# A change to a kernel

A Trainium2 kernel in raw Bass. Each change is traced through the code before it is run; then its result is given, and at the end why.

## The inputs

From the reference program:

~~~python
D_MODEL = 1024
BATCH = 1
SEQ = 256
DEPTH = 4
CHUNK = 64
N_MIXERS = 3
N_LAYERS_A = (DEPTH + 2) // 3
N_LAYERS_B = (DEPTH + 1) // 3
N_LAYERS_C = DEPTH // 3
RMS_EPS = 1e-6
N_MOD = 6
D_FF = -(-8 * D_MODEL // (3 * 256)) * 256
M_D_INNER = 2 * D_MODEL
M_HEAD_DIM = 64
M_HEADS = M_D_INNER // M_HEAD_DIM
M_GROUPS = 8
M_D_STATE = 128
M_D_CONV = 4
M_CONV_DIM = M_D_INNER + 2 * M_GROUPS * M_D_STATE
M_D_IN_PROJ = M_D_INNER + M_CONV_DIM + M_HEADS
R_HEAD_DIM = 64
R_HEADS = D_MODEL // R_HEAD_DIM
R_DECAY_LORA = max(32, int(round(1.8 * D_MODEL ** 0.5 / 32)) * 32)
R_AAA_LORA = max(32, int(round(1.8 * D_MODEL ** 0.5 / 32)) * 32)
R_GATE_LORA = max(32, int(round(0.6 * D_MODEL ** 0.8 / 32)) * 32)
R_GN_EPS = 64e-5
F_HEAD_DIM = 64
F_HEADS = D_MODEL // F_HEAD_DIM
Q_BLOCK = 128
kernel_name = 'hybrid_ssd_rwkv7_fox_adaln_trunk'
~~~

The reference program's inputs, by name, type and shape:

~~~text
x: float32 [1, 256, 1024]
c: float32 [1, 1024]
ada_w: float32 [4, 1024, 6144]
ada_b: float32 [4, 6144]
norm1_w: float32 [4, 1024]
norm2_w: float32 [4, 1024]
ffn_w1: float32 [4, 1024, 2816]
ffn_w3: float32 [4, 1024, 2816]
ffn_w2: float32 [4, 2816, 1024]
m_in_w: float32 [2, 1024, 6176]
m_conv_w: float32 [2, 4, 4096]
m_conv_b: float32 [2, 4096]
m_dt_bias: float32 [2, 32]
m_A_log: float32 [2, 32]
m_D: float32 [2, 32]
m_norm_w: float32 [2, 2048]
m_out_w: float32 [2, 2048, 1024]
r_mix: float32 [1, 6, 1024]
r_w_rkv: float32 [1, 3, 1024, 1024]
r_w0: float32 [1, 1024]
r_w1: float32 [1, 1024, 64]
r_w2: float32 [1, 64, 1024]
r_a0: float32 [1, 1024]
r_a1: float32 [1, 1024, 64]
r_a2: float32 [1, 64, 1024]
r_g1: float32 [1, 1024, 160]
r_g2: float32 [1, 160, 1024]
r_k_k: float32 [1, 1024]
r_k_a: float32 [1, 1024]
r_r_k: float32 [1, 16, 64]
r_lnx_w: float32 [1, 1024]
r_lnx_b: float32 [1, 1024]
r_out_w: float32 [1, 1024, 1024]
f_qkvf_w: float32 [1, 1024, 3088]
f_fgate_b: float32 [1, 16]
f_q_norm_w: float32 [1, 64]
f_k_norm_w: float32 [1, 64]
f_out_w: float32 [1, 1024, 1024]
~~~

## The kernel

This version passes the check below. Parts that the changes do not touch are left out, as marked.

~~~python
from contextlib import ExitStack
import math
import numpy as np
import concourse.bass as bass
from concourse import mybir
ALU = mybir.AluOpType
ACT = mybir.ActivationFunctionType
AX = mybir.AxisListType
F32 = mybir.dt.float32
F32R = mybir.dt.float32r
P = 128
D = 1024
S = 256
# ... lines 14 to 16 left out
NB = 512
# ... lines 18 to 20 left out
M_KT = M_IN // P
M_XBC = 4096
M_G = 8
# ... lines 24 to 36 left out
UNITS = 5
NADA = 24
EARLY = 4
WOVEN = 4
REFILL = (5, 9, 13, 17, 21, 26)
BEFORE_SUMS = max(EARLY + 1, WOVEN + 2)
# ... lines 43 to 69 left out
def trunk(nc, t, out):
    with ExitStack() as ctx:
        def sb(name, shape):
            return ctx.enter_context(nc.sbuf_tensor(name, shape, F32))
        def sem(name):
            return ctx.enter_context(nc.semaphore(name))
# ... lines 76 to 90 left out
        ones = sb("ones", [P, P])
        halves = sb("halves", [P, P])
        upto = sb("upto", [P, 384])
        after = sb("after", [P, P])
# ... lines 95 to 105 left out
        epsc = sb("epsc", [P, 3])
# ... lines 107 to 130 left out
        psum_dve = [ctx.enter_context(nc.psum_tensor(f"psum_dve{i}", [P, NB], F32)) for i in range(2)]
# ... lines 132 to 145 left out
        gx = carve(13312, 3, NB)
        ada = carve(ARENA - 6144, 6, D)
        xbcT = carve(0, 32, S)
        xd = carve(8192, TT, M_IN)
        sqz = carve(8192, M_KT, S)
        scT = carve(12288, M_G, 384)
        dec = carve(15744, 6, 384)
        def decay_place(h):
            return (h + 2) % 6
        m_pieces = part("m_pieces", 18048, TT, 96)
        m_rows = part("m_rows", 18112, 384)
        m_narrow = carve(8192, S)[0:M_H, :]
        f_narrow = carve(10240, S)[0:M_H, :]
        zs = carve(15360, 2, NB)
        rsm = carve(16512, 2, S)
        dtv = carve(18560, 5, TT, M_H)
        fqk = carve(0, 2, KD, S)
        fv = carve(4096, TT, D)
        fsq = carve(8192, 2, NB)
        frs = carve(9216, 2, NB)
        flg = carve(10240, 6, 384)
        fpT = carve(12544, 4, 384)
        fst = carve(14080, 4, 2, R_H)
        ffv = carve(14208, 5, TT, R_H)
        f_pieces = part("f_pieces", 16640, TT, 96)
        f_rows = part("f_rows", 16832, 384)
        A8 = [carve(2048 * i, KD, S) for i in range(8)]
        r_dx, r_xsA, r_xsB, r_s, r_a, r_r, r_k, r_v = A8
        def unsplit(name, off, *shape):
            return nc.alloc_sbuf_tensor_at(name, [P, *shape], F32, offset=w_base + 4 * off)
        NE = 2 * R_H
        r_before, r_P = (unsplit(nm, 2048 * i, NE, CH) for i, nm in enumerate(("r_before", "r_P")))
        r_upto = carve(2048, NE, CH)
        r_KU = unsplit("r_KU", 4096, NE, 2, CH)
        r_Z = carve(16384, NE, CH)
        r_N, r_Arb, r_X = (carve(18432 + 2048 * i, NE, CH) for i in range(3))
        r_GH = arena[:, 18432:24576].rearrange("p (a e d) -> p e a d", a=3, e=NE)[:, :, 0:3:2, :]
        r_wgate = carve(16384, KD, S)
        r_key_query = arena[:, 6144:14336].rearrange("p (a x) -> p a x", a=2)
        r_T = {c: carve(24576 + 512 * (c - 1), KD, HD) for c in (1, 2)}
        r_St = {c: carve(6144 + 512 * (c - 1), KD, HD) for c in (1, 2, 3)}
        r_F1 = carve(7680, KD, HD)
        r_hid = carve(18432, 3, S)
        r_vt = hT[:, :, :].rearrange("p a b -> p (a b)").rearrange("p (t d) -> p t d", t=TT)
        r_bt = arena[:, 0:2048].rearrange("p (t d) -> p t d", t=TT)
        r_kt = arena[:, 4096:6144].rearrange("p (t d) -> p t d", t=TT)
        r_xsR, r_xsG = r_v, carve(21504, KD, S)
        r_raw, r_E = unsplit("r_raw", 4096, KD, S), unsplit("r_E", 6144, KD, S)
        r_gate = r_a
        r_hgS = sb("r_hgS", [P, 2, S])
        r_F2 = r_hgS[:, :, :].rearrange("p a (k d) -> p (a k) d", d=HD)
        part_rows = sb("part_rows", [P, S])
        act_full, act_free = sem("act_bank_full"), sem("act_bank_free")
# ... lines 199 to 204 stand in the diff
        ada_used, unit_used = sem("ada_slot_used"), sem("unit_used")
        hi_ready, split_ready = sem("unit_hi_ready"), sem("unit_split_ready")
        h_hi_ready, h_split, g_hi_ready, g_split = sem("h_hi_ready"), sem("h_split"), sem("g_hi_ready"), sem("g_split")
        ident_ready = sem("identity_ready")
        wn_split = sem("narrow_weight_split")
        vcol_ready = sem("vectors_ready")
        consts, vec_landed, x_landed, row_landed = sem("consts"), sem("vectors_landed"), sem("x_landed"), sem("rows_landed")
        first_tap = sem("conv_first_tap")
        masks_ready, nbias_landed = sem("masks_ready"), sem("narrow_bias_landed")
        selectors_ready, pieces_ready = sem("selectors_ready"), sem("sum_pieces_ready")
        c_landed, qkw_landed, d_landed, dskip_ready = sem("c_landed"), sem("qk_norm_landed"), sem("d_skip_landed"), sem("d_skip_ready")
        cond_ready, seventh_ready = sem("cond_ready"), sem("seventh_tile_updated")
        mod_ready = [sem(f"mod_ready{i}") for i in range(2)]
        pair_added = sem("square_pair_added")
        nsq_ready, rstd_ready, t_ready, h_ready = sem("norm_squares_ready"), sem("rstd_ready"), sem("scaled_ready"), sem("h_ready")
        rows_act, rows_dve = sem("rows_from_act"), sem("rows_from_dve")
        wdt_landed = sem("narrow_weight_landed")
        dt_e, decay_ready = sem("dt_e"), sem("decay_rates_ready")
        xbc_silu, a_ready, gmat_ready = sem("xbc_silu"), sem("log_decay_ready"), sem("gmat_ready")
        z_ready, yz_ready, sq_ready, rs_ready, yn_ready = (sem("z_ready"), sem("yz_ready"), sem("sq_ready"),
                                                          sem("rs_ready"), sem("yn_ready"))
        yn_done = sem("yn_done")
        f_sq, f_rs, f_qk = sem("fox_sq"), sem("fox_rs"), sem("fox_qk_ready")
        f_max, f_exp, f_norm = sem("fox_max"), sem("fox_exp"), sem("fox_pair_normed")
        f_out_hi = sem("fox_result_hi")
        xs_ready, xk_ready, k_scaled = sem("rwkv_xs_ready"), sem("rwkv_key_input_ready"), sem("rwkv_key_scaled")
        r_v2a, r_a2v = sem("rwkv_dve_to_act"), sem("rwkv_act_to_dve")
        r_v2p, r_a2p, inverse_ready = sem("rwkv_dve_to_pe"), sem("rwkv_act_to_pe"), sem("rwkv_first_inverse_ready")
        out_landed = sem("out_landed")
        r_gated = sem("rwkv_result_gated")
        gate_weighted = sem("rwkv_gate_weighted")
        ry_hi_ready, ry_split = sem("rwkv_y_hi_ready"), sem("rwkv_y_split")
        block = ctx.enter_context(nc.Block())
        loads, key_of = [], {}
        def add(key, *parts):
            key_of[key] = len(loads)
            loads.append(parts)
        def slot(n):
            return ring[:, n % RING, :]
        def rows(w, n0, nn):
            return w[:, n0:n0 + nn].rearrange("(k p) n -> p k n", p=P)
        unit_of, n_units = {}, [0]
        def split(key, *parts):
            add(key, *parts)
            unit_of[key_of[key]] = n_units[0]
            n_units[0] += 2
        def load_ada(l, i):
            m, k = divmod(i, 4)
            add(("ada", l, i), (slice(0, SLOT), t["ada_w"][l][256 * k:256 * k + 256, m * D:(m + 1) * D].rearrange(
                "(k p) n -> p k n", p=P), P, D))
        def load_cols(how, key, w, n0):
            how(key, (slice(0, SLOT), rows(w, n0, 256), P, 256))
        def load_down(how, key, w, i):
# ... lines 258 to 335 left out
        def _(pe):
            jobs = {"act": 0, "dve": 0, "aux": 0}
            def open_bank(who):
                n = jobs[who]
                if n >= 2:
                    pe.wait_ge(act_free if who == "act" else dve_free, n - 1)
                return (psum_act if who == "act" else psum_dve)[n % 2]
            def close_bank(who, last):
                jobs[who] += 1
                last.then_inc(act_full if who == "act" else dve_full, 1)
                return jobs[who]
            def open_two(who):
                n = jobs[who]
# ... lines 349 to 354 left out
                banks = psum_act if who == "act" else psum_dve
                return banks[n % 2], banks[(n + 1) % 2]
            def close_two(who, first, second):
                jobs[who] += 2
# ... lines 359 to 361 left out
                return jobs[who]
            def open_aux():
                n = jobs["aux"]
# ... lines 365 to 367 left out
            def close_aux(last):
                jobs["aux"] += 1
                last.then_inc(aux_full, 1)
                return jobs["aux"]
            def note(name):
                mark[name] = (jobs["act"], jobs["dve"])
            def read_out(who, n):
                pe.wait_ge(act_free if who == "act" else dve_free, n)
            def all_read_out():
                if jobs["act"]:
                    pe.wait_ge(act_free, jobs["act"])
                if jobs["dve"]:
                    pe.wait_ge(dve_free, jobs["dve"])
            def mm(o, l, r, start=True, stop=True):
                return nc.tensor.matmul(o, l, r, start=start, stop=stop, skip_group_check=True)
# ... lines 383 to 391 left out
            def freed(key, who):
                release[key_of[key]] = ({"act": act_full, "dve": dve_full}[who], jobs[who])
# ... lines 394 to 407 left out
            def bank_read(who):
                unit_release.append(({"act": act_full, "dve": dve_full}[who], jobs[who]))
# ... lines 410 to 459 left out
            def first_tiles(who, narrow=False, more=None):
                bn = None
                if narrow and who == "act":
                    if jobs["act"]:
                        pe.wait_ge(act_free, jobs["act"])
                    bn, b = psum_act[jobs["act"] % 2], psum_act[(jobs["act"] + 1) % 2]
# ... lines 466 to 514 left out
            def narrow(part, copied, heads):
                read_out("act", copied)
# ... lines 517 to 520 left out
            def reduce_part(l, m):
# ... lines 522 to 524 left out
                for k in range(KD):
                    last = mm(b[:, k:k + 1], v[:, k * P:(k + 1) * P], ones[:, 0:1])
                close_bank("dve", last)
            def part_as_rows(l, m):
# ... lines 529 to 531 left out
                for j in range(4):
                    last = mm(b[32 * j:32 * j + 32, 0:S], ones[:, 0:32], v[:, j * S:(j + 1) * S])
                count["rows copied"] = close_bank("act", last)
            def rows_as_columns():
                read_out("act", count["rows copied"])
# ... lines 537 to 557 left out
            def norm(l, which):
                bank = []
                def pair(j):
# ... lines 561 to 565 left out
                    for k in (2 * j,) if added else (2 * j, 2 * j + 1):
                        if not added:
                            pe.wait_ge(nsq_ready, 5 * norms[0] + (j + 1 if j < 3 else k - 2))
                        last = mm(bank[0][:, 0:S], ones[:, :], nsq[:, k, :], k == 0, k == KD - 1)
# ... lines 570 to 604 left out
            def mamba(o):
                pe.wait_ge(wn_split, 1 if o == 0 else 3)
                note(("conv", o))
                for i in range(16):
                    two_tiles("dve") if i else first_tiles("dve", narrow=True)
                    if i == 1:
                        narrow(m_narrow, jobs["act"], M_H)
# ... lines 612 to 615 left out
                def weave(steps):
                    for at in range(place["step"], place["step"] + steps):
# ... lines 618 to 621 left out
                        last = mm3(psum_acc[g][:, u * S:(u + 1) * S], (w_h[:, k, :], w_l[:, k, :]), h_parts(k), k == 0, k == KD - 1)
                        if k == KD - 1 and u == 0:
                            unit_read(last)
                        elif k == KD - 1:
                            last.then_inc(woven_full, 1)
                            unit_release.append((woven_full, WOVEN * o + g + 1))
                    place["step"] += steps
                weave(12)
                pe.wait_ge(xbc_silu, 16 * o + 8)
                def score(g):
                    b = open_bank("act")
                    mm(b[:, 0:256], xbcT[:, 16 + g, 0:P], xbcT[:, 24 + g, :])
                    close_bank("act", mm(b[:, 256:384], xbcT[:, 16 + g, P:S], xbcT[:, 24 + g, P:S]))
                for j in range(8):
                    b = open_bank("dve")
                    for tt in range(TT):
                        for u in range(2):
                            last = tr(b[:, (2 * tt + u) * P:(2 * tt + u + 1) * P], xbcT[:, 2 * j + u, tt * P:(tt + 1) * P])
                    close_bank("dve", last)
                    if j == 1:
                        running_sums(dtv[:, 4], M_H, 1 if o == 0 else 3)
                        pe.wait_ge(xbc_silu, 16 * o + 16)
                    if j >= 2:
                        score(j - 2)
                    if j == 5:
                        rows_at = sum_rows(m_pieces, 1 + o * 2)
                    weave(2)
                for g in (6, 7):
                    score(g)
                    weave(2)
                note(("head", o))
                for h in range(M_H + 4):
                    if h < M_H:
                        if h == 0:
                            pe.wait_ge(selectors_ready, 3)
                            read_out("dve", rows_at)
                        b = open_bank("act")
                        this = sel_r[0:96, h:h + 1].broadcast_to([96, P])
                        mm(b[:, 0:384], this, m_rows[0:96, :], True, False)
                        close_bank("act", mm(on_diagonals(b), neg_r[:, :], repeated(ident_r), False, True))
                        weave(1)
                    if h >= 4 and h % 2 == 0:
                        p = (h - 4) // 2
                        pe.wait_ge(gmat_ready, M_H // 2 * o + p + 1)
                        b = open_bank("dve")
                        for tt in range(TT):
                            for q in range(2):
                                hh, oo = 2 * p + q, slice(HD * q, HD * q + HD)
                                last = mm(b[oo, tt * P:256], xd[:, tt, hh * HD:(hh + 1) * HD], dec[:, decay_place(hh), 256 * tt:256 + 128 * tt], tt == 0, tt == 1)
                        close_bank("dve", last)
                note(("z", o))
                def square_sums(g):
                    pe.wait_ge(sq_ready, M_G * o + g + 1)
# ... lines 675 to 680 stand in the diff
                    if o == 0:
                        reduced_at(k, {at: (0, m) for at, m in MIXER_REDUCED.items()})
                    pe.wait_ge(yn_ready, M_G * o + k // 2 + 1)
# ... lines 684 to 695 stand in the diff
                note("fox")
                def head_sums(j):
                    pe.wait_ge(f_sq, j + 1)
                    b = open_bank("dve")
                    close_bank("dve", mm(b[:, :], halves[:, :], fsq[:, j % 2, :]))
                for i in range(8):
                    if i == 0:
                        copied = jobs["act"] + 1
                        first_tiles("act", narrow=True)
                    else:
                        two_tiles("act")
                    if i == 1:
                        narrow(f_narrow, copied, R_H)
                    if i == 6:
                        running_sums(ffv[:, 3], R_H, 2)
                    if i:
                        head_sums(i - 1)
                head_sums(7)
                value_job = {}
                def value_steps(n0, n1):
                    if n0 == 0:
                        value_job["bank"] = open_bank("dve")
                        value_job["first"] = count["unit"] % UNITS
                        for u in range(2):
                            next_unit()
                    b, first = value_job["bank"], value_job["first"]
                    def unit_pair(w, k):
                        at = w[:, first, k * P:(k + 1) * P]
                        return bass.AP(w, at.offset, [[UNITS * UNIT, P], [((first + 1) % UNITS - first) * UNIT, 2], [1, P]])
                    for n in range(n0, n1):
                        tt, k = n // KD, n % KD
                        last = mm3(b[:, tt * 256:(tt + 1) * 256], h_parts(k, slice(tt * P, (tt + 1) * P)),
                                   (unit_pair(w_hi, k), unit_pair(w_lo, k)), k == 0, k == KD - 1)
                    if n1 == TT * KD:
                        close_bank("dve", last)
                        bank_read("dve")
                        bank_read("dve")
                for i in range(3):
                    value_steps(0, TT * KD)
                    if i == 0:
                        pe.wait_ge(pieces_ready, 2)
                        b = open_bank("act")
                        for tt in range(TT):
                            last = tr(b[0:96, tt * P:(tt + 1) * P], f_pieces[:, tt, :].bitcast(F32))
                        rows_at = close_bank("act", last)
                note("foxhead")
                pe.wait_ge(f_qk, 8)
                pe.wait_ge(acc_free, 4 * count["down"])
                pe.wait_ge(aux_free, jobs["aux"])
                pe.wait_ge(selectors_ready, 3)
                read_out("act", rows_at)
                mark["foxaux"] = jobs["aux"]
                pair_out = {}
                def heads(p):
# ... lines 750 to 773 left out
                    if p >= 3:
                        read_out("act", mark["foxhead"][0] + 2 * (p - 3) + 2)
# ... lines 776 to 784 left out
                def ready(k):
                    if k in (1, 2):
                        heads(R_H // 2 + k)
                    read_out("dve", pair_out[k])
                down(("fout",), KD, lambda k: (o_hi[:, k, :], o_lo[:, k, :]), norm(2, 1), ready)
            def rwkv():
# ... lines 791 to 800 left out
                release[key_of["rkv", 1, 0]] = (dve_full, jobs["dve"] - 1)
                release[key_of["rkv", 1, 1]] = (dve_full, jobs["dve"])
# ... lines 803 to 825 left out
                for j in range(4):
# ... lines 827 to 835 left out
                    read_out("act", mark["rwkv"][0] + 2)
# ... lines 837 to 889 left out
                def both(pair, lh):
                    n = jobs["aux"]
# ... lines 892 to 907 left out
                def product(lv, pair):
                    if lv == 1:
                        read_out("act", N_read[pair])
# ... lines 911 to 926 left out
                def grow(lv, pair):
                    read_out("dve", P_read[pair])
                    read_out("act", X_read[pair])
# ... lines 930 to 1000 left out
                mark["solved"] = jobs["dve"]
                solved = jobs["act"]
                gate_pair(3)
                freed(("g2",), "act")
                read_out("act", solved)
                read_out("dve", jobs["dve"])
# ... lines 1007 to 1023 left out
                first = jobs["aux"] + 1
# ... lines 1025 to 1036 left out
                read_out("dve", turned)
# ... lines 1038 to 1044 left out
                shifted = jobs["dve"]
# ... lines 1046 to 1053 left out
                read_out("dve", shifted - 1)
                close_two("dve", *outer(open_two("dve"), (1, 2)))
                pe.wait_ge(aux_free, third)
                read_out("dve", shifted)
                close_aux(outer((open_aux(),), (3,))[0])
                note("gn")
                read_out("dve", jobs["dve"])
                pe.wait_ge(aux_free, jobs["aux"])
# ... lines 1062 to 1064 left out
                def square_sums(j):
                    pe.wait_ge(r_a2p, 4 + j + 1)
                    b = open_bank("act")
                    close_bank("act", mm(b[:, :], halves[:, :], arena[:, NB * j:NB * (j + 1)]))
                head_sums(0)
                head_sums(1)
                square_sums(0)
                head_sums(2)
                square_sums(1)
                head_sums(3)
                square_sums(2)
                def result_ready(k):
                    if k == 2:
                        square_sums(3)
# ... lines 1079 to 1115 left out
        def _(dve):
# ... lines 1117 to 1119 left out
            def tell(ins, s=dve_step, hold=True):
                counts[s.name] = counts.get(s.name, 0) + 1
                ins.then_inc(s, 1)
                if hold:
                    dve.wait_ge(s, counts[s.name])
            def take():
                dve.wait_ge(dve_full, job[0] + 1)
                return psum_dve[job[0] % 2]
            def give(ins):
                job[0] += 1
                ins.then_inc(dve_free, 1)
                dve.wait_ge(dve_free, job[0])
# ... lines 1132 to 1145 left out
            def adaln(l, i, first=0, count=4):
# ... lines 1147 to 1149 left out
                for quarter in range(first, first + count):
# ... lines 1151 to 1154 left out
                    raw, scale = slot(n)[:, k * D + hf * NB:k * D + (hf + 1) * NB], col("c", 2 * k4 + k)
                    if k4 == 0 and k == 0:
                        ins = V.tensor_scalar(o, raw, scale, None, ALU.mult)
                    else:
                        ins = V.scalar_tensor_tensor(out=o, in0=raw, scalar=scale, in1=o, op0=ALU.mult, op1=ALU.add)
# ... lines 1160 to 1170 left out
            def stream(until):
                if not rwkv_done[0]:
                    until = min(until, before_rwkv)
                while at["load"] < len(loads):
                    n = at["load"]
                    if n in unit_of:
                        while at["unit"] < unit_of[n] + 2:
                            u = at["unit"]
                            if u >= until:
                                return
                            dve.wait_ge(hi_ready, u + 1)
                            raw = unit_view(n, u - unit_of[n])
                            o = w_lo[:, u % UNITS, :]
                            hi = w_hi[:, u % UNITS, :].bitcast(F32)
                            if len(raw.shape) == 3:
                                o, hi = (v.rearrange("p (k c) -> p k c", k=KD) for v in (o, hi))
                            tell(V.tensor_tensor(o, raw, hi, ALU.subtract), split_ready, hold=False)
                            at["unit"] += 1
                        release[n] = (split_ready, unit_of[n] + 2)
                    elif keys[n][0] == "ada":
                        if u_next(n) >= until:
                            return
                        adaln(*keys[n][1:], at["quarter"], 4 - at["quarter"])
                        at["quarter"] = 0
                    at["load"] += 1
# ... lines 1196 to 1216 left out
            def reduced_part(l, m, turned=True):
                def pairs(v):
                    return v.rearrange("p (j h) -> p j h", h=2)
                bias = pairs(col("ada_b", 48 * l + 8 * m, KD))
                b = take()
                sums = b[:, 0:S].rearrange("p (h j r) -> p j h r", h=2, j=4)[:, :, :, 0] if turned else pairs(b[:, 0:KD])
                if m in (2, 5):
                    give(V.scalar_tensor_tensor(out=pairs(gate[:, m // 5, :]), in0=sums, scalar=1.0, in1=bias,
                                                op0=ALU.add, op1=ALU.add))
                    return
                which, scale = divmod(m, 3)
                v = mcol[:, 16 * which + 8 * scale:16 * which + 8 * scale + 8]
                give(V.tensor_tensor(pairs(v), sums, bias, ALU.add))
                if scale:
# ... lines 1231 to 1283 left out
            def ffn(l):
                f0 = first_unit("up", l, 0, 0)
# ... lines 1286 to 1289 left out
                stream(f0 + UNITS)
                for i in range(KF // 2):
                    stream(f0 + 4 * i + 2 + UNITS)
# ... lines 1293 to 1305 left out
            def mamba(o):
                f0 = first_unit("xbc", o, 0)
                stream(f0 + UNITS)
# ... lines 1309 to 1312 left out
                for j in range(16):
                    stream(f0 + 2 * j + UNITS)
                    b = take()
                    dve.wait_ge(first_tap, 32 * o + 2 * j + 2)
                    for tap in range(1, 4):
                        sft = 3 - (3 - tap)
                        for u in range(2):
                            c = 2 * j + u
                            w = col("m_conv_w", o * 128 + (3 - tap) * 32 + c)
                            ins = V.scalar_tensor_tensor(out=xbcT[:, c, sft:S], in0=b[:, u * S:(u + 1) * S - sft], scalar=w,
                                                         in1=xbcT[:, c, sft:S], op0=ALU.mult, op1=ALU.add)
                            give(ins) if (tap == 3 and u == 1) else tell(ins)
                if o == 0:
                    dve.wait_ge(qkw_landed, 16 * 4)
                    tell(V.tensor_scalar(qkw[:, 0:1], qkw[:, 0:1], HD ** -0.5, None, ALU.mult))
                dve.wait_ge(dt_e, o + 1 if o == 0 else 3)
                if o == 0:
                    dve.wait_ge(decay_ready, 1)
                tell(V.scalar_tensor_tensor(out=dtv[:, 3], in0=dtv[:, 0], scalar=0.0, in1=dtv[:, 2], op0=ALU.max, op1=ALU.add))
                tell(V.scalar_tensor_tensor(out=dtv[:, 4], in0=dtv[:, 3], scalar=-1.0,
                                            in1=rowb[:, 64 + o * 32:96 + o * 32].unsqueeze(1).broadcast_to([P, TT, M_H]),
                                            op0=ALU.mult, op1=ALU.mult), a_ready)
                for j in range(8):
                    b = take()
                    for tt in range(TT):
                        ins = V.tensor_tensor(xd[:, tt, 256 * j:256 * j + 256].rearrange("p (h d) -> p h d", h=4),
                                              b[:, tt * 256:(tt + 1) * 256].rearrange("p (h d) -> p h d", h=4),
                                              dtv[:, 3, tt, 4 * j:4 * j + 4].unsqueeze(2).broadcast_to([P, 4, HD]), ALU.mult)
                        give(ins) if tt else tell(ins)
                    if j == 1:
                        sum_pieces(dtv[:, 0], dtv[:, 2], m_pieces, M_H, (-1.0, 1.0), dtv[:, 1])
                    if j == 5:
                        sum_rows(m_rows)
                    if j == 4:
                        stream(f0 + 36)
                    if j >= 4 and o == 0:
                        quarters(1)
                    if j == 7:
                        stream(f0 + 37)
                a0 = mark[("head", o)][0]
                def pair_out(p):
                    b = take()
                    give(V.scalar_tensor_tensor(out=xbcT[:, p, :], in0=xbcT[:, p, :], scalar=dskip[:, o, p:p + 1],
                                                in1=b[:, 0:256], op0=ALU.mult, op1=ALU.add))
                for h in range(0, M_H, 2):
                    if h >= 4:
                        pair_out((h - 4) // 2)
                    dve.wait_ge(act_free, a0 + h + 2)
                    v = dec[:, decay_place(h):decay_place(h) + 2, :]
                    tell(V.tensor_tensor(v, v, scT[:, h // 4, :].unsqueeze(1).broadcast_to([P, 2, 384]), ALU.mult), gmat_ready)
                    if o == 0 and h % 8 != 4:
                        quarters(2 if h % 8 == 6 else 1)
                    for r in REFILL:
                        if r in (h, h + 1):
                            stream(f0 + 32 + UNITS + 1 + REFILL.index(r))
# ... lines 1368 to 1374 stand in the diff
                        dve.wait_ge(woven_read, WOVEN * o + g + 1)
                    else:
                        dve.wait_ge(act_free, mark[("zdone", o, g)][0])
                    tell(V.tensor_tensor(flat(xbcT[:, 2 * g:2 * g + 2, :]), flat(xbcT[:, 2 * g:2 * g + 2, :]), zs[:, g % 2, :], ALU.mult), yz_ready)
                def normed(g):
                    dve.wait_ge(rs_ready, M_G * o + g + 1)
                    for u in range(2):
                        c = 2 * g + u
                        tell(V.scalar_tensor_tensor(out=xbcT[:, c, :], in0=xbcT[:, c, :], scalar=col("m_norm_w", o * 16 + c),
                                                    in1=rsm[:, g % 2, :], op0=ALU.mult, op1=ALU.mult), yn_done if u else dve_step)
                    v = slice(2 * g, 2 * g + 2)
                    tell(V.tensor_copy(flat(y_hi[:, v, :]), flat(xbcT[:, v, :])))
                    tell(V.tensor_tensor(flat(y_lo[:, v, :]), flat(xbcT[:, v, :]), flat(y_hi[:, v, :]).bitcast(F32), ALU.subtract), yn_ready)
                m0 = first_unit("mout", o, 0)
                for g in range(BEFORE_SUMS):
                    gated(g)
                for g in range(BEFORE_SUMS - EARLY):
                    normed(g)
                for g in range(BEFORE_SUMS, M_G):
                    normed(g - EARLY)
                    gated(g)
                stream(m0 + UNITS)
                for g in range(EARLY, M_G):
                    normed(g)
                    stream(m0 + UNITS + g - EARLY)
                for k, m in MIXER_REDUCED.items() if o == 0 else ():
                    stream(m0 + min(k + 1, M_KT - 3) + UNITS)
                    reduced_part(0, m)
                stream(m0 + M_KT + UNITS - 3)
            def fox():
                f0 = first_unit("qkv", 0)
                stream(f0 + UNITS)
                tell(V.memset(f_pieces[:, :, :].bitcast(F32), 0.0))
                def scaled(i):
                    dve.wait_ge(f_rs, i + 1)
                    m, j = i // 4, i % 4
                    v = flat(fqk[:, m, 2 * j:2 * j + 2, :])
                    tell(V.scalar_tensor_tensor(out=v, in0=v, scalar=qkw[:, m:m + 1], in1=frs[:, i % 2, :], op0=ALU.mult, op1=ALU.mult), f_qk)
                for i in range(8):
                    stream(f0 + 2 * i + 2 + UNITS)
                    if i == 4:
                        dve.wait_ge(dt_e, 2)
                        tell(V.scalar_tensor_tensor(out=ffv[:, 3], in0=ffv[:, 0], scalar=0.0, in1=ffv[:, 2], op0=ALU.min, op1=ALU.subtract), a_ready)
                    if i == 5:
                        sum_pieces(ffv[:, 0], ffv[:, 2], f_pieces, R_H, (1.0, -1.0))
                    b = take()
                    give(V.tensor_copy(frs[:, i % 2, :], b[:, :]))
                    if i:
                        scaled(i - 1)
                def values_out(i):
                    b = take()
                    give(V.tensor_copy(fv[:, :, 256 * i:256 * i + 256], b[:, :].rearrange("p (t d) -> p t d", t=TT)))
                for i in range(3):
                    stream(f0 + 16 + 2 * i + UNITS)
# ... lines 1429 to 1433 left out
                for p in range(R_H // 2 + 4):
# ... lines 1435 to 1456 left out
                    if p >= R_H // 2:
                        stream(f0 + 26 + min(p - R_H // 2, 2))
# ... lines 1459 to 1676 left out
        def _(act):
# ... lines 1678 to 1680 left out
            def tell(ins, s=act_step, hold=True):
                counts[s.name] = counts.get(s.name, 0) + 1
                ins.then_inc(s, 1)
                if hold:
                    act.wait_ge(s, counts[s.name])
            def take():
                act.wait_ge(act_full, job[0] + 1)
                return psum_act[job[0] % 2]
            def give(ins):
                job[0] += 1
                ins.then_inc(act_free, 1)
                act.wait_ge(act_free, job[0])
# ... lines 1693 to 1699 left out
            def stream(until):
                if not rwkv_done[0]:
                    until = min(until, before_rwkv)
                while at[0] < min(until, n_units[0]):
                    u = at[0]
                    n = split_loads[u // 2]
                    if u % 2 == 0:
                        act.wait_ge(landed[n % RING], arrive_at[n])
                    if u >= UNITS:
                        act.wait_ge(*unit_release[u - UNITS])
                    o = w_hi[:, u % UNITS, :]
                    raw = unit_view(n, u % 2)
                    if len(raw.shape) == 3:
                        o = o.rearrange("p (k c) -> p k c", k=KD)
                    tell(A(o, raw, ACT.Copy), hi_ready)
                    at[0] += 1
# ... lines 1716 to 1718 left out
            def norm(l, which):
# ... lines 1720 to 1730 left out
                give(A(rstd[:, :], b[:, 0:S], ACT.Ln, scale=1.0 / D, bias=epsc[:, 0:1]))
                tell(A(rstd[:, :], rstd[:, :], ACT.Exp, scale=-0.5), rstd_ready)
# ... lines 1733 to 1735 left out
                for k in range(KD):
                    act.wait_ge(t_ready, KD * norms[0] + k + 1)
                    shift = mcol[:, 16 * which + k:16 * which + k + 1]
                    if (l, which) == (1, 0):
                        tell(A(hT[:, k, :], hT[:, k, :], ACT.Identity, bias=shift), h_ready, hold=False)
                    else:
                        tell(A(h_hi2[which][:, k, :], hT[:, k, :], ACT.Identity, bias=shift), h_hi_ready, hold=False)
                norms[0] += 1
            def ffn(l):
                f0 = first_unit("up", l, 0, 0)
# ... lines 1746 to 1748 left out
                for i in range(KF // 2):
                    stream(f0 + 4 * i + UNITS)
# ... lines 1751 to 1754 left out
                    stream(f0 + 4 * i + 2 + UNITS)
# ... lines 1756 to 1766 left out
            def log1p_exp(v, heads):
                b = take()
                give(A(v[:, 0], b[:, 0:TT * heads].rearrange("p (t h) -> p t h", t=TT), ACT.Copy))
                tell(A(v[:, 1], v[:, 0], ACT.Abs))
                tell(A(v[:, 2], v[:, 1], ACT.Exp, scale=-1.0))
                tell(A(v[:, 2], v[:, 2], ACT.Ln, bias=epsc[:, 2:3]), dt_e)
            def mamba(o):
                f0 = first_unit("xbc", o, 0)
                stream(f0 + UNITS)
                b = take()
                if o == 0:
                    act.wait_ge(nbias_landed, 32)
                give(A(m_narrow, b[0:M_H, 0:S], ACT.Identity, bias=nbias[0:M_H, o:o + 1]))
                def time_steps():
                    log1p_exp(dtv, M_H)
                    if o == 0:
                        act.wait_ge(row_landed, 16 * N_ROWS)
                        tell(A(rowb[:, 64:128], rowb[:, 64:128], ACT.Exp), decay_ready)
                d0 = mark[("conv", o)][1]
                def bank_of(j):
                    return d0 + j
                def first_taps(j):
                    act.wait_ge(dve_full, bank_of(j) + 1)
                    b = psum_dve[bank_of(j) % 2]
                    for u in range(2):
                        c = 2 * j + u
                        tell(A(xbcT[:, c, :], b[:, u * S:(u + 1) * S], ACT.Identity, scale=col("m_conv_w", o * 128 + 96 + c),
                               bias=col("m_conv_b", o * 32 + c)), first_tap)
                def silu(j):
                    act.wait_ge(dve_free, bank_of(j) + 1)
                    v = flat(xbcT[:, 2 * j:2 * j + 2, :])
                    tell(A(v, v, ACT.Silu), xbc_silu)
                for j in range(16):
                    stream(f0 + 2 * j + UNITS)
                    first_taps(j)
                    if j == 3:
                        time_steps()
                    if 3 < j < 6:
                        silu(2 * j - 8)
                        silu(2 * j - 7)
                    if j > 5:
                        silu(j - 2)
                stream(f0 + 32 + UNITS)
                silu(14)
                silu(15)
                log_exp_table()
                for g in range(M_G):
                    b = take()
                    give(A(scT[:, g, :], b[:, 0:384], ACT.Copy))
                for h in range(M_H):
                    b = take()
                    if h == 0:
                        act.wait_ge(pieces_ready, 1 + o * 2)
                    if h >= 6 and h % 2 == 0:
                        act.wait_ge(dve_full, mark[("head", o)][1] + (h - 6) // 2 + 1)
                    tell(A(dec[:, decay_place(h), 0:256], b[:, 0:256], ACT.Exp, bias=dtv[:, 1, 0, h:h + 1]))
# ... lines 1823 to 1828 stand in the diff
                        act.wait_ge(dve_full, mark[("head", o)][1] + M_H // 2 - 1)
                    if g >= 2:
                        act.wait_ge(yz_ready, M_G * o + g - 1)
                    if g < WOVEN:
                        act.wait_ge(woven_full, WOVEN * o + g + 1)
                        tell(A(zs[:, g % 2, :], psum_acc[g][:, :], ACT.Silu), woven_read)
                    else:
                        b = take()
                        give(A(zs[:, g % 2, :], b[:, :], ACT.Silu))
                def squares(g):
# ... lines 1839 to 1848 stand in the diff
                    gated(g)
                    if g:
                        squares(g - 1)
                log_exp_table()
                for g in range(EARLY):
                    inv_rms(g)
                squares(BEFORE_SUMS - 1)
                for g in range(BEFORE_SUMS, M_G):
                    gated(g)
                    squares(g)
                log_exp_table()
                stream(m0 + UNITS)
                for g in range(EARLY, M_G):
                    inv_rms(g)
                    stream(m0 + UNITS + g - EARLY)
                for k in MIXER_REDUCED if o == 0 else ():
                    stream(m0 + k + UNITS - 1)
                    rows_out()
                stream(m0 + M_KT + UNITS - 2)
            def fox():
                f0 = first_unit("qkv", 0)
                stream(f0 + UNITS)
                b = take()
                give(A(f_narrow[0:R_H, :], b[0:R_H, 0:S], ACT.Identity, bias=nbias[0:R_H, 2:3]))
                def project(i):
                    b = take()
                    m, j = i // 4, i % 4
                    tell(A(fsq[:, i % 2, :], b[:, :], ACT.Square), f_sq)
                    give(A(flat(fqk[:, m, 2 * j:2 * j + 2, :]), b[:, :], ACT.Copy))
                def inv_rms(i):
                    act.wait_ge(dve_free, mark["fox"][1] + i + 1 + (i >= 5))
                    tell(A(frs[:, i % 2, :], frs[:, i % 2, :], ACT.Ln, scale=1.0 / HD, bias=epsc[:, 0:1]))
                    tell(A(frs[:, i % 2, :], frs[:, i % 2, :], ACT.Exp, scale=-0.5), f_rs)
                for i in range(8):
                    stream(f0 + 2 * i + UNITS)
                    project(i)
                    if i == 1:
                        log1p_exp(ffv, R_H)
                    stream(f0 + 2 * i + 2 + UNITS)
                    if i:
                        inv_rms(i - 1)
                inv_rms(7)
                b = take()
                tell(A(f_rows[0:96, P:384], b[0:96, 0:S], ACT.Copy))
                give(A(f_rows[0:96, 0:P], b[0:96, 0:P], ACT.Copy))
                stream(f0 + 20 + UNITS)
                d0 = mark["foxhead"][1] + 1
                x0 = mark["foxaux"]
                for p in range(R_H // 2 + 3):
                    if p < R_H // 2:
                        for h in (2 * p, 2 * p + 1):
                            act.wait_ge(f_max, h + 1)
                            b = psum_acc[(x0 + h) % 4]
                            tell(A(flg[:, h % 6, 0:P], b[:, 0:P], ACT.Exp, bias=fst[:, 1, 0, h:h + 1], accum_out=fst[:, 2, 0, h:h + 1]))
                            ins = A(flg[:, h % 6, P:384], b[:, P:384], ACT.Exp, bias=fst[:, 1, 1, h:h + 1], accum_out=fst[:, 2, 1, h:h + 1])
# ... lines 1904 to 1910 left out
                    if p == R_H // 2 - 2:
                        stream(f0 + 26)
                    if p == R_H // 2 + 2:
                        stream(f0 + 24 + UNITS + 1)
                    if p >= 3:
                        act.wait_ge(dve_full, d0 + p - 2)
                        tell(A(o_hi[:, p - 3, :], psum_dve[(d0 + p - 3) % 2][:, 0:256], ACT.Copy), f_out_hi)
                    if p == R_H // 2:
                        stream(f0 + 28)
                stream(first_unit("fout", 0) + KD + UNITS - 2)
            def rwkv():
# ... lines 1922 to 1929 left out
                for j in range(4):
                    for dst, w in ((r_s, "r_w0"), (r_a, "r_a0")):
                        b = take()
                        for u in range(2):
                            k = 2 * j + u
                            ins = A(dst[:, k, :], b[:, u * S:(u + 1) * S], ACT.Sigmoid, bias=col(w, k))
# ... lines 1936 to 1945 left out
                tell(A(flat(r_s), flat(r_s), ACT.Exp, scale=-E_HALF), r_a2v)
# ... lines 1947 to 1951 left out
                tell(A(flat(r_E), flat(r_dx), ACT.Exp, scale=E_HALF), r_a2v)
                features(r_raw, 0)
                for j in range(4):
                    act.wait_ge(dve_free, mark["ksum"][1] + j + 1)
                    v = flat(r_xsB[:, 2 * j:2 * j + 2, :])
                    tell(A(v, v, ACT.Ln))
                    tell(A(v, v, ACT.Exp, scale=-0.5), r_a2v)
                tell(A(flat(r_dx), flat(r_dx), ACT.Exp, scale=-E_HALF), r_a2v)
# ... lines 1960 to 2020 left out
                for k in range(KD):
                    tell(A(r_wgate[:, k, :], r_gate[:, k, :], ACT.Identity, scale=col("r_lnx_w", k)), gate_weighted)
# ... lines 2023 to 2031 left out
                def log_variance(j):
                    b = take()
                    give(A(flat(r_dx[:, 2 * j:2 * j + 2, :]), b[:, :], ACT.Ln, scale=1.0 / HD, bias=epsc[:, 1:2]))
                def inverse_deviation(j):
                    v = flat(r_dx[:, 2 * j:2 * j + 2, :])
                    tell(A(v, v, ACT.Exp, scale=-0.5), r_a2v)
# ... lines 2038 to 2099 left out
            for j in (0, 2):
                b = take()
                give(A(x_rows[:, :, 2 * j * P:(2 * j + 2) * P], b[:, :].rearrange("p (t d) -> p t d", t=TT), ACT.Copy))
                tell(A(small[:, 0:1], epsc[:, 2:3], ACT.Copy), rows_act)
        @block.gpsimd
        def _(pool):
# ... lines 2106 to 2117 left out
            done(G.memset(ones[:, :], 1.0))
# ... lines 2119 to 2132 left out
            done(G.memset(epsc[:, 0:1], EPS))
            done(G.memset(epsc[:, 1:2], R_GN_EPS))
            done(G.memset(epsc[:, 2:3], 1.0))
# ... lines 2136 to 2199 left out
~~~

## The check

Each version is built for the chip and then run in the instruction-level simulator with its race detector on. The run must end, and the outputs must be finite and agree with the reference within bounds. A version can fail by a data race, a semaphore race, a deadlock, NaN or inf, wrong values, a read of memory that it has not written, or a refusal by the build. The simulator fills memory that was never written with NaN and refuses most reads of bytes that still belong to an earlier tile. The race detector takes semaphore waits and drains, with what follows from them, as order. Queue order serves between TensorE's matmuls and transposes, except in the row-tile case below; on another engine it does not order a compute instruction's write after an earlier compute instruction's read, whatever the distance. It also counts as data races, when nothing orders them, two engines on one PSUM bank and 32-partition quadrant, reads included; two matmuls from different row tiles of one tiling mode into one bank and quadrant; and two Pool instructions in which different Q7 cores both read or both write the same 16 partitions, the cores being counted from each operand's start partition. A wait on an engine's compute instruction covers its earlier compute instructions. Most reads of SBUF or PSUM bytes last written under another tensor's name are refused, padding included.

## Change 1, to the kernel above

~~~diff
--- before.py
+++ after.py
@@ -199,6 +199,7 @@
         dve_full, dve_free = sem("dve_bank_full"), sem("dve_bank_free")
         aux_full, aux_free = sem("aux_bank_full"), sem("aux_bank_free")
         woven_full, woven_read = sem("woven_gates_full"), sem("woven_gates_read")
+        early_full, early_read = sem("early_group_sums_full"), sem("early_group_sums_read")
         acc_full, acc_free = sem("acc_full"), sem("acc_free")
         act_step, dve_step, pool_step = sem("act_step"), sem("dve_step"), sem("pool_step")
         landed = [sem(f"slot_landed{i}") for i in range(RING)]
@@ -675,6 +676,13 @@
                     b = open_bank("act")
                     mm(b[:, 0:256], ones[:, :], sqz[:, 2 * g, :], True, False)
                     close_bank("act", mm(b[:, 0:256], ones[:, :], sqz[:, 2 * g + 1, :], False, True))
+                def early_sums():
+                    read_out("dve", jobs["dve"])
+                    for g in range(EARLY):
+                        pe.wait_ge(sq_ready, M_G * o + g + 1)
+                        v = psum_dve[g // 2][:, 256 * (g % 2):256 * (g % 2) + 256]
+                        mm(v, ones[:, :], sqz[:, 2 * g, :], True, False)
+                        mm(v, ones[:, :], sqz[:, 2 * g + 1, :], False, True).then_inc(early_full, 1)
                 def normed(k):
                     if 1 <= k <= M_G - EARLY:
                         square_sums(EARLY + k - 1)
@@ -684,12 +692,12 @@
                 for i in range(WOVEN, BEFORE_SUMS):
                     two_tiles("act")
                     note(("zdone", o, i))
-                for g in range(EARLY):
-                    square_sums(g)
+                early_sums()
                 for i in range(BEFORE_SUMS, M_G):
                     two_tiles("act")
                     note(("zdone", o, i))
                 pe.wait_ge(woven_read, WOVEN * (o + 1))
+                pe.wait_ge(early_read, EARLY * (o + 1))
                 down(("mout", o), M_KT, lambda k: (y_hi[:, k, :], y_lo[:, k, :]), norm(3 * o, 1), normed)
             def fox():
                 pe.wait_ge(wn_split, 2)
@@ -1368,7 +1376,9 @@
                     if o == 0 and h % 8 == 4:
                         quarters(1)
                 pair_out(14)
+                stream(f0 + 32 + 2 * WOVEN + UNITS - 1)
                 pair_out(15)
+                stream(f0 + 32 + 2 * WOVEN + UNITS)
                 def gated(g):
                     stream(f0 + 32 + 2 * g + UNITS)
                     if g < WOVEN:
@@ -1823,6 +1833,7 @@
                     give(A(dec[:, decay_place(h), 256:384], b[:, 256:384], ACT.Exp, bias=dtv[:, 1, 1, h:h + 1]))
                     if h in REFILL:
                         stream(f0 + 32 + UNITS + 1 + REFILL.index(h))
+                stream(f0 + 32 + 2 * WOVEN + UNITS)
                 def gated(g):
                     stream(f0 + 32 + 2 * g + UNITS)
                     if g == 0:
@@ -1839,10 +1850,15 @@
                     act.wait_ge(yz_ready, M_G * o + g + 1)
                     tell(A(flat(sqz[:, 2 * g:2 * g + 2, :]), flat(xbcT[:, 2 * g:2 * g + 2, :]), ACT.Square), sq_ready)
                 def inv_rms(g):
-                    b = take()
                     if g >= 2:
                         act.wait_ge(yn_done, M_G * o + g - 1)
-                    give(A(rsm[:, g % 2, :], b[:, 0:256], ACT.Ln, scale=1.0 / 256, bias=epsc[:, 0:1]))
+                    if g < EARLY:
+                        act.wait_ge(early_full, EARLY * o + g + 1)
+                        v = psum_dve[g // 2][:, 256 * (g % 2):256 * (g % 2) + 256]
+                        tell(A(rsm[:, g % 2, :], v, ACT.Ln, scale=1.0 / 256, bias=epsc[:, 0:1]), early_read)
+                    else:
+                        b = take()
+                        give(A(rsm[:, g % 2, :], b[:, 0:256], ACT.Ln, scale=1.0 / 256, bias=epsc[:, 0:1]))
                     tell(A(rsm[:, g % 2, :], rsm[:, g % 2, :], ACT.Exp, scale=-0.5), rs_ready)
                 m0 = first_unit("mout", o, 0)
                 for g in range(BEFORE_SUMS):
~~~

### Trace

1. The diff, hunk by hunk.
 - Semaphores: adds `early_full` and `early_read`.
 - PE `early_sums`: for groups 0 to 3, two matmuls each into `psum_dve[g // 2]`, columns `256 * (g % 2)` onward, incrementing `early_full`.
 - PE, z phase: `early_sums()` replaces four `square_sums(g)` jobs on `psum_act`, and an `early_read` wait is added before `down`.
 - DVE: a `stream` call after `pair_out(14)` and another after `pair_out(15)`, limits f0+44 and f0+45.
 - ACT: a `stream` call with limit f0+45 after the head loop.
 - ACT `inv_rms`: for g < 4 it reads `psum_dve` behind `early_full` and increments `early_read`; otherwise it takes an act bank as before. `take()` moves after the `yn_done` wait.

2. Constants. EARLY = 4, WOVEN = 4, BEFORE_SUMS = max(5, 6) = 6, M_G = 8. Mamba runs for o = 0 and 1. `early_full` goes 1..4 for o = 0 and 5..8 for o = 1; the waits `EARLY * o + g + 1` match. `early_read` reaches 4 and then 8, matching `EARLY * (o + 1)`. One engine increments each, in order, one per group, so neither count is ambiguous.

3. Act bank numbering. Old PE order: tiles 4, 5, sums 0-3, tiles 6, 7, sums 4-7. New order: tiles 4, 5, 6, 7, then sums 4-7 from `normed(k)`. On ACT, `gated(4)`, `gated(5)` take two banks, `inv_rms(0..3)` takes none, `gated(6)`, `gated(7)` take two, and `inv_rms(4..7)` takes four. Both sides drop exactly four jobs, and the `zdone` marks are noted from the same counter. The parity agrees.

4. Do the early sums overwrite a `psum_dve` bank still in use? `read_out("dve", jobs["dve"])` waits for `dve_free` to equal every dve job so far, of which `pair_out(15)` is the last; `give` increments only after its read. That closes the earlier use. Later use of the banks comes after `pe.wait_ge(early_read, EARLY * (o + 1))`, which stands before `down`.

5. Accumulation flags. Group 0 uses start True, then False, on columns 0:256 of bank 0. Group 1 then starts in columns 256:512 of the same bank. By the Trainium skill's PSUM page, a `first_mm` clears the written bits of the whole 2 KiB bank but not its data. Group 0 has already finished its two matmuls, so its data stand. No value is spoiled.

6. Can the new stream calls deadlock? Woven steps: 12 + 8*2 + 2*2 + 32 = 64 = 4 groups * 2 units * 8, so the last woven matmul is issued at h = 31. ACT's last refill has limit f0+32+5+1+5 = f0+43. The new call goes through u = f0+44, needing the release of u-5 = f0+39, the second unit of woven group 3: `woven_full` at 4*o+4. PE issues it directly after closing act bank h = 31, which ACT's head loop has already taken before this call. ACT therefore proceeds. DVE before `pair_out(15)` needs `hi_ready` for f0+43, which ACT gives after its head loop. That loop at h = 30 waits for the dve bank of pair 12, long before `pair_out(15)`. No cycle appears.

7. Can PE block in `early_sums`? It waits up to `sq_ready` 8*o+4, given by `squares(3)`. ACT runs `gated(g)` then `squares(g - 1)`, so `squares(3)` follows `gated(4)`, whose tile PE has issued already. DVE's `yz_ready` for group 3 needs `woven_read` only. PE advances. For `inv_rms(2)`, `yn_done` 8*o+1 comes from DVE `normed(0)`, which needs `rs_ready` from `inv_rms(0)`. No cycle there either.

8. ACT's read beside PE's writes. Each bank holds two groups: bank 0 has g = 0 and 1, bank 1 has g = 2 and 3. The write side is
 `mm(v, ones[:, :], sqz[:, 2 * g + 1, :], False, True).then_inc(early_full, 1)`
 and the read side is `act.wait_ge(early_full, EARLY * o + g + 1)`.
 For o = 0, g = 0, ACT waits for `early_full` >= 1. That covers PE's work through group 0 only. Group 1's two matmuls write columns 256:512 of the same `psum_dve[0]`, all 128 partitions, so all four quadrants. Does anything order ACT's read of columns 0:256 with them?

9. Orders from PE to ACT: before `inv_rms(0)`, ACT's last printed wait on PE is `take()` for tile 5, closed before `early_sums` begins. The gate's stream limit f0+47 needs releases up to unit f0+41, belonging to tile 4. `squares(4)` waits for DVE's `yz_ready`, which depends on ACT's gates. `log_exp_table()` is left out, and no printed line gives it a wait on PE. Nothing brings group 1's matmuls before the read.

10. Orders from ACT to PE: group 1 waits for `sq_ready` 2, an ACT instruction earlier than the read. PE does not wait on `early_read` until after all four groups. So the read is not ordered before group 1 either. Timing favours PE finishing first, since squares 0-3 are done before `gated(5)` ends, but the detector counts waits, not times.

11. The second bank repeats it. `inv_rms(2)` waits for `early_full` 3 and `yn_done` 1, neither covering group 3's matmuls into `psum_dve[1]`. Groups 1 and 3 are safe, being last in their banks. The skill's PSUM page states that a TensorE write and a ScalarE read in one bank and quadrant collide even at disjoint columns, so the separate halves are no protection.

12. Remaining operands: ACT reads PSUM fp32 into SBUF, which is legal; the matmul output is 256 columns inside one bank; `ones` and `sqz` are the same operands as before. The counts and streams close. The fault met first is the unordered ScalarE read of group 0 against TensorE's write of group 1 in bank 0, independent of schedule for a detector based on waits. The forecast is a data race, of the PSUM bank kind.

Verdict before the run: it fails with a data race (chance of passing: 6 in 100).

### Result

The version failed with a data race.

~~~text
PsumBankConflict: PSUM bank conflict (core 0): Activation READ(psum_dve0) and the earlier PE WRITE(psum_dve0) both use PSUM bank 6, partitions 0-31, and nothing orders them: the earlier instruction is PE instruction #1346 and engine Activation is only synchronized with PE instructions through #1344.
Prior Instruction I-1616 :  PE Matmult out=[dt.float32@psum_dve0_set+256:[[512, 128], [1, 256]]] in=[dt.float32@arena_set+8960:[[25600, 128], [1, 256]], dt.float32@ones_set:[[128, 128], [1, 128]]] start_tensor_calc=False stop_tensor_calc=True tile_size=(128, 128) tile_position=(0, 0)  update:S[early_group_sums_full]++1
Current Instruction I-19554 : ACT Activation wait:S[early_group_sums_full]>=1 out=[dt.float32@arena_set+16512:[[25600, 128], [1, 256]]] in=[dt.float32@psum_dve0_set:[[512, 128], [1, 256]], dt.float32@epsc_set:[[3, 128], [1, 1]], 0.00390625, 0] func=ActivationFunctionType.Ln  update:S[early_group_sums_read]++1
~~~

## Trying a fix

Step 8, with steps 9 to 11, found it: PE #1346 is group 1's second matmul, `psum_dve0` offset 256, and `early_group_sums_full` >= 1 covers PE only through #1344. ACT must wait for each bank's second group: counts 2, 2, 4, 4 above `EARLY * o`.

~~~diff
--- before.py
+++ after.py
@@ -1854,5 +1854,5 @@
                         act.wait_ge(yn_done, M_G * o + g - 1)
                     if g < EARLY:
-                        act.wait_ge(early_full, EARLY * o + g + 1)
+                        act.wait_ge(early_full, EARLY * o + 2 * (g // 2) + 2)
                         v = psum_dve[g // 2][:, 256 * (g % 2):256 * (g % 2) + 256]
                         tell(A(rsm[:, g % 2, :], v, ACT.Ln, scale=1.0 / 256, bias=epsc[:, 0:1]), early_read)
~~~

Each ACT read now follows both groups' matmuls in its bank, for both values of `o`. ACT issues `squares(0)` to `squares(4)` before `inv_rms(0)`, so PE can reach counts 2 and 4 without a cycle. Increments stay ordered on PE, and `early_read` still guards reuse before `down`. The main remaining risk is a second fault in the moved bank waits or the new `stream` limits, whose left-out parts cannot be checked. Chance of passing: 88 in 100.

The patched version passed the check.

The passing run bears out the counts 2, 2, 4, 4 for both values of `o`, and the new bank jobs and `stream` limits held, though the patched version was not run on a chip. It cures the fault. Given up is ACT's read of a bank's first group while PE still writes the second, the very overlap at fault. `psum_dve[1]` is mended by the same line; no other place shows the slip.

## Why change 1 failed

The rule is from the check and the Trainium skill's PSUM page: a TensorE write and a ScalarE read of one bank and 32-partition quadrant conflict even at disjoint columns. Before the change each sum took its own act bank under `open_bank`, `take` and `give`.

The page gives `PSUM_COLLISION`, with mostly wrong read data, if the accesses overlap on a chip. No wait in change 1 prevents that overlap; it was not run on a chip.

The trace in hindsight. Step 8 decided it: the wait of 1 "covers PE's work through group 0 only", while group 1 writes the other half of the bank. Steps 9 and 10 shut out another order in both directions, and the message confirms that the read was unordered.

Recounted: 64 woven steps, stream limits f0+43, f0+44, f0+45 and f0+47, releases f0+39 and f0+41, four act jobs fewer on each side, `yn_done` 8*o+1. All hold.

Step 9 rested on the left-out `log_exp_table`; the message settles that it gives no order past #1344. Step 11's second conflict, group 2's read against group 3's write in bank 1, was not reported by the failing run; the patched version lacks it, waiting for 4. The passing run also settles steps 6 and 7 for the simulator.

To carry over. When results that had a PSUM bank each are packed several to a bank, check that each read by another engine is ordered by waits against every TensorE write into that bank, not just against the write of its own columns, unless the quadrants differ. Either order will do: the reader waits for the write, or TensorE waits for the read before it writes.
